# A change to a kernel

A Trainium2 kernel in Tile for eight cores. Each change is traced through the code before it is run; then its result is given, and at the end why.

## The inputs

From the reference program:

~~~python
D_MODEL = 1024
BATCH = 1
SEQ = 1024
DEPTH = 2
N_MIX = 2
N_RWKV = (DEPTH + 1) // 2
N_ATTN = DEPTH // 2
N_VRES = max(N_RWKV - 1, 0)
RWKV_HEAD = 64
RWKV_HEADS = D_MODEL // RWKV_HEAD
DECAY_LORA = 64
ICLR_LORA = 64
VRES_LORA = 32
GATE_LORA = 128
GN_EPS = 64e-5
HEAD_DIM = 64
N_Q_HEADS = D_MODEL // HEAD_DIM
N_KV_HEADS = 4
GROUP = N_Q_HEADS // N_KV_HEADS
QKV_DIM = (N_Q_HEADS + 2 * N_KV_HEADS) * HEAD_DIM
WINDOW = 128
BLOCK = 128
ROPE_THETA = 500000.0
ROPE_DIM = HEAD_DIM // 4
D_FF = ((8 * D_MODEL // 3 + 255) // 256) * 256
RMS_EPS = 1e-6
kernel_name = "hybrid_rwkv7_swa_sink_swiglu_sandwich"
_drawn_inputs = setup_float32
def setup_float32(seed: int = 0) -> dict:
    key = jax.random.key(0)
    ks = iter(jax.random.split(key, 40))
    D, H, N = D_MODEL, RWKV_HEADS, RWKV_HEAD
    nrm = lambda shape, scale: scale * jax.random.normal(next(ks), shape, jnp.float32)
    return {
        "x": nrm((BATCH, SEQ, D), 1.0),
        "norm_g": 1.0 + nrm((DEPTH, 4, D), 0.05),
        "rwkv_x_mix": jax.random.uniform(next(ks), (N_RWKV, 6, D), jnp.float32),
        "rwkv_w_rkv": nrm((N_RWKV, 3, D, D), D ** -0.5),
        "rwkv_w0": jax.random.uniform(next(ks), (N_RWKV, D), jnp.float32, -6.5, -1.5),
        "rwkv_w1": nrm((N_RWKV, D, DECAY_LORA), D ** -0.5),
        "rwkv_w2": nrm((N_RWKV, DECAY_LORA, D), 0.1 * DECAY_LORA ** -0.5),
        "rwkv_a0": nrm((N_RWKV, D), 0.1),
        "rwkv_a1": nrm((N_RWKV, D, ICLR_LORA), D ** -0.5),
        "rwkv_a2": nrm((N_RWKV, ICLR_LORA, D), 0.5 * ICLR_LORA ** -0.5),
        "rwkv_v0": 1.0 + nrm((N_VRES, D), 0.1),
        "rwkv_v1": nrm((N_VRES, D, VRES_LORA), D ** -0.5),
        "rwkv_v2": nrm((N_VRES, VRES_LORA, D), 0.5 * VRES_LORA ** -0.5),
        "rwkv_g1": nrm((N_RWKV, D, GATE_LORA), D ** -0.5),
        "rwkv_g2": nrm((N_RWKV, GATE_LORA, D), GATE_LORA ** -0.5),
        "rwkv_k_k": 0.85 + nrm((N_RWKV, D), 0.05),
        "rwkv_k_a": 1.0 + nrm((N_RWKV, D), 0.05),
        "rwkv_r_k": -0.04 + nrm((N_RWKV, H, N), 0.05),
        "rwkv_lnx_w": 1.0 + nrm((N_RWKV, D), 0.05),
        "rwkv_lnx_b": nrm((N_RWKV, D), 0.02),
        "rwkv_w_o": nrm((N_RWKV, D, D), D ** -0.5),
        "attn_w_qkv": nrm((N_ATTN, D, QKV_DIM), D ** -0.5),
        "attn_b_qkv": nrm((N_ATTN, QKV_DIM), 0.02),
        "attn_sinks": nrm((N_ATTN, N_Q_HEADS), 1.0),
        "attn_w_o": nrm((N_ATTN, N_Q_HEADS * HEAD_DIM, D), (N_Q_HEADS * HEAD_DIM) ** -0.5),
        "attn_b_o": nrm((N_ATTN, D), 0.02),
        "ffn_w_gate_up": nrm((DEPTH, D, 2 * D_FF), D ** -0.5),
        "ffn_w_down": nrm((DEPTH, D_FF, D), D_FF ** -0.5),
    }
def setup_float32(seed=0):
    import zlib
    import numpy as np
    out = dict(_drawn_inputs(seed))
    spreads = {}
    factors = {'rwkv_w1': 8.0, 'rwkv_w2': 8.0, 'attn_sinks': 6.84}
    for name, (base, spread) in spreads.items():
        noise = np.random.default_rng([zlib.crc32(name.encode()), seed]).standard_normal(out[name].shape)
        drawn = base * np.exp(spread * noise) if base else spread * noise
        out[name] = __import__('jax').numpy.asarray(drawn.astype(out[name].dtype))
    for name, factor in factors.items():
        out[name] = (out[name] * factor).astype(out[name].dtype)
    return out
def setup_inputs():
    return {k: jnp.asarray(v).astype(jnp.bfloat16) for k, v in setup_float32(0).items()}
~~~

## The kernel

This version passes the check below. Parts that the changes do not touch are left out, as marked.

~~~python
import numpy as np
import ml_dtypes
import concourse.bass as bass
import concourse.tile as tile
from concourse import mybir
from concourse.replica_groups import PhysicalAddress, get_dma_mask_from_physical, logical_to_physical_core_id
from concourse.kernels.custom_comms.mesh import tile_mesh_allgather_device, tile_mesh_alltoall_device
BF = mybir.dt.bfloat16
F32 = mybir.dt.float32
ACT = mybir.ActivationFunctionType
ALU = mybir.AluOpType
AX = mybir.AxisListType
GROUPS = [list(range(8))]
C8 = ("core_a", "core_b", "hbm")
P = 128
# ... lines 16 to 20 left out
REF = REXP * float(np.log(2.0))
C0 = -0.5 * float(np.exp(-0.5))
def input_shard_spec():
    return {
        "rwkv_w0": (None, C8),
        "rwkv_a0": (None, C8),
        "rwkv_k_k": (None, C8),
        "rwkv_k_a": (None, C8),
        "rwkv_lnx_w": (None, C8),
        "rwkv_lnx_b": (None, C8),
        "rwkv_w2": (None, None, C8),
        "rwkv_a2": (None, None, C8),
        "rwkv_g2": (None, None, C8),
        "rwkv_r_k": (None, C8, None),
    }
def _consts():
    s = np.arange(128)[:, None]
    t = np.arange(128)[None, :]
    eye = (s == t).astype(np.float32)
# ... lines 40 to 46 stand in the diff
    sm = np.ones((128, 512), np.float32)
    sm[:, ::128] = 0.0
    cols.append(sm)
    hs = np.zeros((128, 2), np.float32)
    hs[:64, 0] = 1
    hs[64:, 1] = 1
    cols.append(hs)
    return np.concatenate(cols, axis=1).astype(ml_dtypes.bfloat16)
def _shift():
    t = np.arange(128)
    out = np.zeros((128, 384), np.float32)
    out[t, t] = 1
    out[t, 128 + t] = -1
    out[t[:-1], 128 + t[1:]] = 1
    out[:, 256:384] = 1
    return out.astype(ml_dtypes.bfloat16)
def _rope():
    pos = np.arange(1024, dtype=np.float32)
    inv = (np.float32(500000.0) ** (-np.arange(0, 16, 2, dtype=np.float32) / np.float32(16.0))).astype(np.float32)
    ang = (pos[:, None] * inv[None, :]).astype(np.float32)
    c, s = np.cos(ang), np.sin(ang)
    return np.concatenate([c, c, s, s], axis=1).astype(np.float32)
def _amask():
    q = np.arange(128)[:, None]
    kj = np.arange(256)[None, :]
    rel = q + 128 - kj
    band = (rel >= 0) & (rel < 128)
    out = np.zeros((8, 128, 256), np.float32)
    for c in range(8):
        ok = band & ((c > 0) | (kj >= 128))
        out[c] = np.where(ok, 0.0, -1e30)
    return out.astype(ml_dtypes.bfloat16)
def kernel(tc, ins, outs):
    nc = tc.nc
    V, S, G, T, SY = nc.vector, nc.scalar, nc.gpsimd, nc.tensor, nc.sync
    def act(out, in_, func=ACT.Copy, **kw):
        return S.activation(out, in_, func, **kw)
    cst_d = nc.inline_tensor(_consts(), "cst_tab")
    sh_d = nc.inline_tensor(_shift(), "shift_tab")
    rope_d = nc.inline_tensor(_rope(), "rope_tab")
    pmt = np.ones((1024, 1), np.float32)
# ... lines 88 to 90 left out
    pid = SY.partition_id()
# ... lines 92 to 94 left out
    with es:
        cp = es.enter_context(tc.sbuf_pool(name="cp", bufs=1))
        wpA = es.enter_context(tc.sbuf_pool(name="wpA", bufs=NWA))
        psA_cm = tc.psum_pool(name="psA", bufs=4)
        psA = psA_cm.__enter__()
        pp_cm = tc.psum_pool(name="ps1", bufs=4)
        ps1 = pp_cm.__enter__()
        def pbank(dt=F32):
            return ps1.tile([P, 512 if dt == F32 else 1024], dt, name="pj", tag="pj")
        bk = {"p": psA}
        def cbank(dt=F32):
            return bk["p"].tile([P, 512 if dt == F32 else 1024], dt, name="cj", tag="cj")
        NCST = 128 * 12 + 512 + 2
        cst = cp.tile([P, NCST], BF, name="cst")
        IDN = cst[:, 0:128]
        NDG = cst[:, 128:256]
        GM = cst[:, 256:768]
        M8 = cst[:, 768:896]
        LV = {b: cst[:, 896 + 128 * i: 1024 + 128 * i] for i, b in enumerate((8, 16, 32, 64))}
        BON = cst[:, 1408:1536]
        SCM = cst[:, 1536:2048]
        HS = cst[:, 2048:2050]
        wk_cm = tc.sbuf_pool(name="wk", bufs=1)
        wk = wk_cm.__enter__()
        wa2 = wk.tile([P, 128], BF, name="wa2")
        g2 = wk.tile([P, 128], BF, name="g2")
        prf = wk.tile([P, 12], F32, name="prf")
        Sbd = [wk.tile([P, 128], BF, name=f"Sbd{c}") for c in range(8)]
        Abd = [wk.tile([P, 128], BF, name=f"Abd{c}") for c in range(8)]
        ysend = wk.tile([P, 8, 128], BF, name="ysend")
        outs_h = []
        for hf in range(2):
            outs_h.append(dict(
                bt=wk.tile([P, 512], BF, name=f"bt{hf}"),
                kt=wk.tile([P, 512], BF, name=f"kt{hf}"), ar=wk.tile([P, 4, 2, 128], BF, name=f"ar{hf}"),
                gt=wk.tile([P, 512], BF, name=f"gt{hf}"), bv=wk.tile([P, 512], BF, name=f"bv{hf}"),
                eC=wk.tile([P, 4], F32, name=f"eC{hf}"), pC=wk.tile([P, 4], F32, name=f"pC{hf}")))
        pre_cm = tc.sbuf_pool(name="pre", bufs=1, side="right")
        pre = pre_cm.__enter__()
        rkvT = [pre.tile([P, 8, 128], BF, name=f"rkvT{i}") for i in range(2)] + [wk.tile([P, 8, 128], BF, name="vT")]
        for hf in range(2):
            outs_h[hf]["v"] = rkvT[2][:, 4 * hf:4 * hf + 4, :].rearrange("p c t -> p (c t)")
        lor = pre.tile([P, 8, 256], BF, name="lor")
        hp_cm = tc.sbuf_pool(name="hp", bufs=1, side="right")
        hp = hp_cm.__enter__()
        xp_cm = tc.sbuf_pool(name="xp", bufs=1, side="right")
        xp = xp_cm.__enter__()
        xo = cp.tile([P, D], BF, name="xo")
        SY.dma_start(out=xo[:], in_=x[0, bass.ds(pid * 128, 128), :])
        gnt = xp.tile([P, 8], BF, name="gnt")
        S.dma_start(out=gnt[:], in_=ins["norm_g"][0, 0, :].rearrange("(p k) -> p k", k=8))
        mixt = xp.tile([P, 6, 8], BF, name="mixt")
        S.dma_start(out=mixt[:], in_=ins["rwkv_x_mix"][0].rearrange("j (p k) -> p j k", k=8))
        xpT = xp.tile([P, 8], BF, name="xpT")
        SY.dma_start(out=xpT[:], in_=x[0, bass.ds((pid * 128 + 1023) % 1024, 1), :].rearrange("o (p k) -> p (o k)", k=8))
        sht = xp.tile([P, 384], BF, name="sht")
        S.dma_start(out=sht[:], in_=sh_d[:])
        pmk = xp.tile([P, 1], F32, name="pmk")
        SY.dma_start(out=pmk[:], in_=pm_d[bass.ds(pid * 128, 128), :])
        raws = {}
        for j in (3, 4, 5):
            w_ = 128 if j == 5 else 64
            r_ = xp.tile([P, 8, w_], BF, name=f"raw{j}")
            SY.dma_start(out=r_[:], in_=ins[{3: "rwkv_w1", 4: "rwkv_a1", 5: "rwkv_g1"}[j]][0].rearrange("(p k) n -> p k n", k=8))
            raws[j] = r_
        wrkv = [None] * 3
        def ldw(j, hs, after=None):
            if wrkv[j] is None:
                wrkv[j] = wpA.tile([P, 8, D], BF, name="w", tag="w")
            src = ins["rwkv_w_rkv"][0, j].rearrange("(p k) n -> p k n", k=8)
            for h in hs:
                cs = slice(512 * h, 512 * h + 512)
                if after is not None:
                    G.tensor_copy(wrkv[j][0:1, 0, 512 * h:512 * h + 1], after)
                SY.dma_start(out=wrkv[j][:, :, cs], in_=src[:, :, cs])
        ldw(1, (0, 1))
        ldw(0, (0,))
        prm = xp.tile([P, 7], BF, name="prm")
        for i, n in enumerate(["rwkv_w0", "rwkv_a0", "rwkv_k_k", "rwkv_k_a", "rwkv_lnx_w", "rwkv_lnx_b"]):
            SY.dma_start(out=prm[:, i:i + 1], in_=ins[n].rearrange("o p -> p o"))
# ... lines 175 to 180 stand in the diff
        def slot(pool):
            w = pool.tile([P, 8, D], BF, name="w", tag="w")
            if gate["ap"] is not None:
                G.tensor_copy(w[0:1, 0, 0:1], gate["ap"])
                G.tensor_copy(w[0:1, 0, 512:513], gate["ap"])
            return w
        def ld_rows(pool, src, r0, nt):
            w = slot(pool)
            SY.dma_start(out=w[:, 0:nt, :], in_=src[r0:r0 + nt * 128, :].rearrange("(k p) n -> p k n", p=P))
            return w
        def ld_gu(pool, l, n):
            w = slot(pool)
            wd = 512 if n < 5 else 256
            src = ins["ffn_w_gate_up"][l].rearrange("(k p) n -> p k n", k=8)
            SY.dma_start(out=w[:, :, 0:wd], in_=src[:, :, n * 512:n * 512 + wd])
            SY.dma_start(out=w[:, :, 512:512 + wd], in_=src[:, :, FF + n * 512:FF + n * 512 + wd])
            return w
        def ld_qkv(pool, c0, cn):
            w = slot(pool)
            src = ins["attn_w_qkv"][0].rearrange("(k p) n -> p k n", k=8)
            SY.dma_start(out=w[:, :, 0:cn], in_=src[:, :, c0:c0 + cn])
# ... lines 202 to 210 left out
        state = {"next": 0}
        def prefetch(pool):
            if state["next"] < len(jobs):
                queue.append((jobs[state["next"]](pool), pool))
                state["next"] += 1
        freed = []
        def take():
            w, pool = queue.pop(0)
            freed.append(pool)
# ... lines 220 to 228 left out
        G.memset(nh[:], -0.5)
# ... lines 230 to 242 left out
        def scl(j, ks, eng):
            o, w_ = {3: (0, 64), 4: (64, 64), 5: (128, 128)}[j]
            for k in ks:
                if eng is S:
                    act(WL[:, k, o:o + w_], raws[j][:, k, :], ACT.Copy, scale=mixf[:, j, k:k + 1])
# ... lines 248 to 250 left out
        def mix(j, on_pool=False):
            t_ = xp.tile([P, 8, 128], BF, name=f"xd{j}")
            m_ = (pre if j == 2 else xp).tile([P, 8, 128], BF, name=f"xm{j}")
            (G if on_pool else V).tensor_tensor(t_[:], hx[:, :, 1, :], mixt[:, j, :].unsqueeze(2).to_broadcast([P, 8, 128]), ALU.mult)
            V.tensor_tensor(m_[:], t_[:], hx[:, :, 0, :], ALU.add)
            xm[j] = m_
        def oproj_(j, nw=0, half=None):
# ... lines 258 to 260 left out
            for h in range(2) if half is None else (half,):
# ... lines 262 to 265 left out
                if h == 0:
                    for _ in range(nw):
# ... lines 268 to 270 left out
        cc = ccm.__enter__()
# ... lines 272 to 275 left out
        mcm.__enter__()
        pw0 = pbank()
        for _ in range(12):
# ... lines 279 to 289 left out
        V.tensor_tensor(rsx[:, 0:1], ssx[:, 0:1], ssx[:, 1:2], ALU.add)
        V.tensor_copy(rsx[:, 1:2], px_[:, 0:1])
        V.tensor_scalar(rsx[:], rsx[:], 1.0 / D, 1e-6, ALU.mult, ALU.add)
        G.tensor_tensor(rsx[:], rsx[:], nh[:, 0:2], ALU.pow)
        scl(5, range(4), G)
# ... lines 295 to 301 left out
        for _ in range(8):
            T.matmul(pw0[:], wu0[:, 0:128], wu0[:], start=True, stop=True)
        for i in range(4):
            ph = pbank()
            for q in range(2):
                k = 2 * i + q
                T.matmul(ph[:, q * 256:q * 256 + 256], hb[:].rearrange("t (p k) -> t k p", k=8)[:, k, :], sht[:, 0:256], start=True, stop=True)
            if i in (0, 2):
                V.tensor_tensor(hx[:, 2 * i:2 * i + 2, :, :].rearrange("p k a t -> p k (a t)"), ph[:].rearrange("p (k f) -> p k f", k=2), gnt[:, 2 * i:2 * i + 2].unsqueeze(2).to_broadcast([P, 2, 256]), ALU.mult)
            else:
                for q in range(2):
                    k = 2 * i + q
                    act(hx[:, k, :, :].rearrange("p a t -> p (a t)"), ph[:, q * 256:q * 256 + 256], ACT.Copy, scale=gnf[:, k:k + 1])
        V.tensor_tensor(hx[:, :, 1, 0], hx[:, :, 1, 0], xg[:], ALU.add)
# ... lines 316 to 320 left out
        for k in range(8):
            T.matmul(pl[0][0:64, 0:128], raws[3][:, k, :], hx[:, k, 0, :], start=(k == 0), stop=False, skip_group_check=True)
        for k in range(8):
            T.matmul(pl[0][64:128, 0:128], raws[4][:, k, :], hx[:, k, 0, :], start=(k == 0), stop=False, skip_group_check=True)
# ... lines 325 to 330 left out
        V.tensor_scalar(prf[:, 9:10], prm[:, 3:4], -0.5, 1.0, ALU.mult, ALU.add)
# ... lines 332 to 334 left out
        bonr = wk.tile([P, 128], BF, name="bonr")
        V.tensor_scalar(bonr[:], BON, rkp, None, ALU.mult)
        a2a(1)
        for k in range(8):
            T.matmul(pl[0][:, 0:128], WL[:, k, 0:128], hx[:, k, 1, :], start=False, stop=(k == 7), skip_group_check=True)
        for k in range(8):
            T.matmul(pl[1][:, 0:128], WL[:, k, 128:256], hx[:, k, 1, :], start=False, stop=(k == 7))
        act(mine[:, 0:128], pl[0][:, 0:128], ACT.Copy)
        act(mine[0:64, 0:128], pl[0][0:64, 0:128], ACT.Tanh)
        thg = xp.tile([P, 128], BF, name="thg")
        act(thg[:], pl[1][:, 0:128], ACT.Tanh, scale=0.5)
        V.tensor_scalar(mine[:, 128:256], thg[:], 0.5, 0.5, ALU.mult, ALU.add)
# ... lines 347 to 350 left out
        for _ in range(4):
# ... lines 352 to 354 left out
        mcm.__exit__(None, None, None)
        ng8 = xp.tile([8, D], BF, name="ng8")
        SY.dma_start(out=ng8[:], in_=ins["norm_g"].rearrange("l n d -> (l n) d"))
        gT = cp.tile([P, 8, 8], F32, name="gT")
        pgT = pbank(BF)
        for k in range(8):
            T.transpose(pgT[:, k * 8:(k + 1) * 8], ng8[:, k * 128:(k + 1) * 128], IDN[0:8, 0:8])
        act(gT[:].rearrange("p k n -> p (k n)"), pgT[:, 0:64])
        for c in range(8):
            G.memset(Sbd[c][:], 0.0)
            G.memset(Abd[c][:], 0.0)
        sf0 = wk.tile([P, 64], F32, name="sf0")
        V.memset(sf0[:], 0.0)
        sb0 = wk.tile([P, 64], BF, name="sb0")
# ... lines 369 to 371 left out
        xxs = {b: [wk.tile([P, 2, 128], BF, name=f"xx{b}_{i}") for i in range(4)] for b in (8, 16, 32)}
        def preset(ts):
            for t_ in ts:
                G.tensor_copy(t_[:], IDN.unsqueeze(1).to_broadcast([P, 2, 128]))
        def h1(shape, dt, name, bufs=1):
            return hp.tile(shape, dt, name=name, bufs=bufs)
        H = [dict(), dict()]
        def half(j, hf):
            return rkvT[j][:, 4 * hf:4 * hf + 4, :].rearrange("p c t -> p (c t)")
        def ksqr(hf):
            ksq = h1([P, 512], BF, "ksq", 2)
            act(ksq[:], half(1, hf), ACT.Square, scale=kkp)
            H[hf]["ksq"] = ksq
        def kss(hf):
            ksq = H[hf]["ksq"]
# ... lines 387 to 391 left out
            G.tensor_tensor(rk8[:], rk8[:], nh[:, 0:8], ALU.pow)
            H[hf]["rk8"] = rk8
        def rkb_(hf):
            rk8 = H[hf]["rk8"]
            rkb = h1([P, 8, 64], BF, "rkb", 2)
            V.tensor_copy(rkb[:], rk8[:].unsqueeze(2).to_broadcast([P, 8, 64]))
            H[hf]["rkb"] = rkb
        def lora(hf, fin=True):
# ... lines 400 to 404 left out
            act(lg[:], pz[:], ACT.Tanh, scale=0.5, bias=w0h)
            tha = h1([P, 512], BF, "tha", 2)
            act(tha[:], pa[:], ACT.Tanh, scale=0.5, bias=a0h)
            hold["tha"] = tha
            H[hf].update(tha=tha, lg=lg)
            if fin:
                lga(hf)
        def lga(hf):
            lg = H[hf]["lg"]
            act(lg[:], lg[:], ACT.Identity, scale=C0, bias=rb[:, 2:3])
        def scan(hf):
            lg = H[hf]["lg"]
            lc = h1([P, 512], F32, "lc", 2)
            V.tensor_tensor_scan(lc[:], SCM, lg[:], 0.0, ALU.mult, ALU.add)
            H[hf].update(lc=lc)
        def kkn_(hf):
            rkb = H[hf]["rkb"]
            prs = pbank()
            for j in range(4):
                T.matmul(prs[:, j * 128:(j + 1) * 128], rkb[:, 2 * j:2 * j + 2, :].rearrange("p a b -> p (a b)"), IDN, start=True, stop=True)
            kkn = h1([P, 512], BF, "kkn", 2)
            V.scalar_tensor_tensor(kkn[:], half(1, hf), kkp, prs[:], ALU.mult, ALU.mult)
            H[hf]["kkn"] = kkn
        def um(hf):
            tha = H[hf]["tha"]
            u_ = h1([P, 512], BF, "u_", 2)
            V.tensor_scalar(u_[:], tha[:], 0.5, 0.5, ALU.mult, ALU.add)
            m_ = h1([P, 512], BF, "m_", 2)
            V.tensor_scalar(m_[:], tha[:], kc2, kc1, ALU.mult, ALU.add)
            H[hf].update(u=u_, m=m_)
        def exps(hf):
            A = outs_h[hf]
            lc = H[hf]["lc"]
            ep = h1([P, 4, 129], BF, "ep", 2)
            G.memset(ep[:, :, 0:1], float(2.0 ** REXP))
            lc3 = lc[:].rearrange("p (c t) -> p c t", c=4)
            em = h1([P, 512], BF, "em", 2)
            act(em[:], lc[:], ACT.Exp, scale=-1.0, bias=rb[:, 1:2])
            act(ep[:, :, 1:129], lc3, ACT.Exp, bias=rb[:, 0:1])
# ... lines 444 to 458 stand in the diff
        def bonus(hf):
            A = outs_h[hf]
            rkk = h1([P, 512], BF, "ksq", 2)
            G.tensor_tensor(rkk[:], half(0, hf), H[hf]["k"][:], ALU.mult)
            pb = pbank()
            T.matmul(pb[:], bonr[:], rkk[:], start=True, stop=True)
            V.tensor_tensor(A["bv"][:], A["v"], pb[:], ALU.mult)
            pg = pbank()
            T.matmul(pg[:], g2[:], lor[:, 4 * hf:4 * hf + 4, 128:256], start=True, stop=True)
            act(A["gt"][:], pg[:])
        idb = IDN.unsqueeze(1).to_broadcast([P, 2, 128])
        def bc2(m):
            return m.unsqueeze(1).to_broadcast([P, 2, 128])
        def flat(t_):
            n = len(t_.shape)
            return t_[:].rearrange("p a b -> p (a b)" if n == 3 else "p a b c -> p (a b c)")
        C = [dict() for _ in range(8)]
# ... lines 476 to 505 stand in the diff
                for h in range(2):
                    T.transpose(pd[:, h * 128:(h + 1) * 128], dt[:, h, :], IDN)
                dd = h5()
                nc.any.tensor_copy(flat(dd), pd[:, 0:256])
                C[j]["dd"] = dd
            yield
            for j in js:
                dt, dd = C[j]["dt"], C[j]["dd"]
                p1 = bank_()
                for h in range(2):
                    T.matmul(p1[:, h * 256:h * 256 + 128], dt[:, h, :], dd[:, h, :], start=True, stop=True)
                    T.matmul(p1[:, h * 256 + 128:h * 256 + 256], dd[:, h, :], dt[:, h, :], start=True, stop=True)
                d2 = t4()
                nc.any.tensor_copy(flat(d2), p1[:])
                C[j]["d2"] = d2
            yield
            for j in js:
                idt, d2 = C[j]["idt"], C[j]["d2"]
                p2 = bank_()
                for h in range(2):
                    o = h * 256
                    T.matmul(p2[:, o:o + 128], IDN, idt[:, h, :], start=True, stop=False)
                    T.matmul(p2[:, o:o + 128], d2[:, h, 0, :], idt[:, h, :], start=False, stop=True)
                    T.matmul(p2[:, o + 128:o + 256], IDN, IDN, start=True, stop=False)
                    T.matmul(p2[:, o + 128:o + 256], d2[:, h, 1, :], d2[:, h, 0, :], start=False, stop=True)
                bd4 = t4()
                nc.any.tensor_copy(flat(bd4), p2[:])
                C[j]["bd4"] = bd4
            yield
# ... lines 535 to 542 stand in the diff
                G.tensor_scalar(dg[:], IDN, O(j, "eC")[:, j % 4:j % 4 + 1], None, ALU.mult)
                tp = bank_()
                T.matmul(tp[:, 0:128], O(j, "v")[:, SL[j]], IDN, start=True, stop=True)
                T.matmul(tp[:, 128:256], O(j, "bt")[:, SL[j]], dg[:], start=True, stop=True)
                T.matmul(tp[:, 256:384], O(j, "kt")[:, SL[j]], dg[:], start=True, stop=True)
                T.matmul(tp[:, 384:512], O(j, "ar")[:, j % 4, 0, :], NDG, start=True, stop=True)
                tk = ck.tile([P, 5, 128], BF, name="tk")
                nc.any.tensor_copy(tk[:, 0:4, :].rearrange("p a k -> p (a k)"), tp[:])
                C[j]["tk"] = tk
            yield
            for j in js:
                bd4 = C[j]["bd4"]
                p3 = bank_()
                for h in range(2):
                    T.matmul(p3[:, h * 128:h * 128 + 128], bd4[:, h, 0, :], bd4[:, h, 1, :], start=True, stop=True)
                    T.matmul(p3[:, 256 + h * 128:h * 128 + 384], bd4[:, h, 1, :], bd4[:, h, 0, :], start=True, stop=True)
                tt = ck.tile([P, 2, 2, 128], BF, name="T")
                nc.any.tensor_copy(flat(tt), p3[:])
                C[j]["tt"] = tt
            yield
            for j in js:
# ... lines 564 to 570 stand in the diff
                def blk(ap, par):
                    return ap.rearrange("p (n o b) -> p n o b", o=2, b=b)[:, :, par, :]
                def out(ap):
                    return ap.rearrange("p (n b) -> p n b", b=b)
                for j in js:
                    tt = C[j]["tt"]
                    px = bank_()
                    if b < 64:
                        xx = xxs[b][j % 4]
                        for h in range(2):
                            o = out(px[:, h * 64:h * 64 + 64])
                            T.matmul(o, IDN, blk(IDN, 0), start=True, stop=False)
                            T.matmul(o, C[j][b][:, h, :], blk(tt[:, 0, h, :], 0), start=False, stop=True)
                        nc.any.tensor_copy(blk(xx[:].rearrange("p h t -> p (h t)"), 0), out(px[:, 0:128]))
# ... lines 585 to 591 stand in the diff
                    tt, xx = C[j]["tt"], C[j]["xx"]
                    pn = bank_()
                    if b < 64:
                        for h in range(2):
                            T.matmul(out(pn[:, h * 64:h * 64 + 64]), tt[:, 1, h, :], blk(xx[:, h, :], 0), start=True, stop=True)
                            T.matmul(out(pn[:, 128 + h * 64:h * 64 + 192]), xx[:, h, :], blk(tt[:, 1, h, :], 1), start=True, stop=True)
                        for q in range(2):
                            nc.any.tensor_copy(blk(tt[:, q].rearrange("p h t -> p (h t)"), q), out(pn[:, 128 * q:128 * q + 128]))
                    else:
                        for h in range(2):
                            T.matmul(pn[0:64, h * 64:h * 64 + 64], xx[64:128, h * 64:h * 64 + 64], tt[64:128, 1, h, 64:128], start=True, stop=True)
                        nc.any.tensor_copy(tt[0:64, 1, :, 64:128], pn[0:64, 0:128].rearrange("p (h t) -> p h t", h=2))
            yield
            for j in js:
                tt, tk = C[j]["tt"], C[j]["tk"]
                pw = bank_()
                for h in range(2):
                    T.matmul(pw[:, h * 128:(h + 1) * 128], tt[:, 1, h, :], tk[:, 3:5, 64 * h:64 * h + 64], start=True, stop=True)
                wu = ck.tile([P, 2, 2, 64], BF, name="wu")
                nc.any.tensor_copy(flat(wu), pw[:, 0:256])
                C[j]["wu"] = wu
            yield
            for j in js:
                g, tk, wu = (C[j][n] for n in ("g", "tk", "wu"))
                pq = bank_()
                for h in range(2):
                    T.matmul(pq[64 * h:64 * h + 64, 0:64], wu[:, h, 0, :], tk[:, 1, 64 * h:64 * h + 64], start=True, stop=True)
                for h in range(2):
# ... lines 620 to 626 stand in the diff
        def carry(js, ck):
            for c in js:
                if c == 7:
                    continue
                tk, wu = C[c]["tk"], C[c]["wu"]
                pC = O(c, "pC")[:, c % 4:c % 4 + 1]
                pst = cbank()
                for h in range(2):
                    ph = slice(64 * h, 64 * h + 64)
                    T.matmul(pst[ph, 0:64], tk[:, 2, ph], tk[:, 0, ph], start=True, stop=False, skip_group_check=True)
                    T.matmul(pst[ph, 0:64], tk[:, 1, ph], wu[:, h, 1, :], start=False, stop=False, skip_group_check=True)
                T.matmul(pst[:, 0:64], Abd[c][:], chain["sb"][:], start=False, stop=True, skip_group_check=True)
                sb = ck.tile([P, 64], BF, name="sbf")
                V.scalar_tensor_tensor(sb[:], chain["sf"][:], pC, pst[:, 0:64], ALU.mult, ALU.add)
                sf = ck.tile([P, 64], F32, name="sf")
                V.scalar_tensor_tensor(sf[:], chain["sf"][:], pC, pst[:, 0:64], ALU.mult, ALU.add)
                for h in range(2):
                    ph = slice(64 * h, 64 * h + 64)
                    G.tensor_copy(Sbd[c + 1][ph, ph], sb[ph, :])
                chain["sf"], chain["sb"] = sf, sb
        def yout(js, ck):
            st = []
            for q in range(0, len(js), 2):
                py = cbank()
                for i in range(2):
                    c = js[q + i]
                    g, tk, wu, zt = (C[c][m] for m in ("g", "tk", "wu", "zt"))
                    T.matmul(py[:, i * 128:(i + 1) * 128], zt[:], Sbd[c][:], start=True, stop=False, skip_group_check=True)
# ... lines 655 to 662 stand in the diff
                    V.bn_stats(bs[:, i, :], py[:, 64 * i:64 * i + 64])
                for i in range(4):
                    V.bn_aggr(mv[:, i, :], bs[:, i, :])
                rg = ck.tile([P, 4], F32, name="rg", bufs=2)
                V.tensor_scalar(rg[:], mv[:, :, 1], 64e-5, None, ALU.add)
                G.tensor_tensor(rg[:], rg[:], nh[:, 0:4], ALU.pow)
                yc = ck.tile([P, 4, 64], BF, name="yc", bufs=2)
                V.tensor_tensor(yc[:], py[:, 0:256].rearrange("p (a k) -> p a k", k=64), mv[:, :, 0].unsqueeze(2).to_broadcast([P, 4, 64]), ALU.subtract)
                st.append((js[q], rg, yc))
            for c, rg, yc in st:
                V.tensor_tensor(yc[:], yc[:], rg[:].unsqueeze(2).to_broadcast([P, 4, 64]), ALU.mult)
                pyt = cbank(BF)
                for i in range(2):
                    T.transpose(pyt[:, i * 128:(i + 1) * 128], yc[:, 2 * i:2 * i + 2, :].rearrange("p a k -> p (a k)"), IDN)
                yl = ck.tile([P, 256], BF, name="yl", bufs=2)
                act(yl[:], pyt[:, 0:256], ACT.Identity, scale=lnw, bias=lnb)
# ... lines 679 to 684 stand in the diff
        with tc.manual_schedule(engines={mybir.EngineType.PE, mybir.EngineType.Pool, mybir.EngineType.DVE, mybir.EngineType.Activation}):
            ksqr(0)
            ksqr(1)
            kss(0)
            kss(1)
            preset(xxs[8])
            lora(0)
            um(0)
            rkb_(0)
            oproj_(0, half=0)
            scan(0)
            kkn_(0)
            lora(1, False)
            exps(0)
# ... lines 699 to 720 stand in the diff
            ccm.__exit__(None, None, None)
            gate["ap"] = ksend[2][0:1, 7, 0:1]
            for _ in range(NWA):
                prefetch(wpA)
            gate["ap"] = None
            G.tensor_copy(gbc[0:1, :, 0:1], ksend[2][0:1, 4:8, 0:1])
            for i, (l, n) in enumerate(((0, 1), (0, 3), (1, 1), (1, 3))):
                SY.dma_start(out=gbc[:, i, :], in_=ins["norm_g"][l, n:n + 1, :].to_broadcast([P, D]))
        gbc = cp.tile([P, 4, D], BF, name="gbc")
        rope2 = cp.tile([P, 2, 16], F32, name="rope2")
        SY.dma_start(out=rope2[:].rearrange("p a b -> p (a b)"), in_=rope_d[bass.ds(pid * 128, 128), :])
        amask = cp.tile([P, 256], BF, name="amask")
# ... lines 733 to 744 stand in the diff
        pre_cm.__exit__(None, None, None)
        pp_cm.__exit__(None, None, None)
        psB_cm = tc.psum_pool(name="psB", bufs=4, reuse_waits="tile")
# ... lines 748 to 754 stand in the diff
        while not done:
            done = next(sA, "end") == "end"
            next(sB)
        carry([0, 1, 2, 3], ckA)
        next(sB, None)
        next(sB, None)
        yout([0, 1], ckA)
        next(sB, None)
        next(sB, None)
        yout([2, 3], ckA)
        for _ in sB:
            pass
        bk["p"] = psB
        carry([4, 5, 6, 7], ckB)
        yout([4, 5, 6, 7], ckB)
        yT = cp.tile([P, 8, 128], BF, name="yT")
        tile_mesh_alltoall_device(tc, yT[:], ysend[:], replica_groups=GROUPS)
        ckB_cm.__exit__(None, None, None)
        ckA_cm.__exit__(None, None, None)
        wk_cm.__exit__(None, None, None)
        psB_cm.__exit__(None, None, None)
        psA_cm.__exit__(None, None, None)
        pw_ = es.enter_context(tc.psum_pool(name="pw", bufs=1, reuse_waits="tile"))
        ps = es.enter_context(tc.psum_pool(name="ps", bufs=7, reuse_waits="tile"))
        junk = pw_.tile([P, 512], F32, name="junk")
        def warm(n, src):
            for _ in range(n):
                T.matmul(junk[:], IDN, src, start=True, stop=True)
        def bank(dt=F32):
            return ps.tile([P, 512 if dt == F32 else 1024], dt, name="pst", tag="ps")
        wpC = es.enter_context(tc.sbuf_pool(name="wpC", bufs=NWC, reuse_waits="tile"))
        for _ in range(NWC):
            prefetch(wpC)
        ap_ = es.enter_context(tc.sbuf_pool(name="tp", bufs=1, reuse_waits="tile"))
        tp2 = es.enter_context(tc.sbuf_pool(name="tp2", bufs=2, reuse_waits="tile"))
        brow = ap_.tile([1, 1024], BF, name="brow")
        SY.dma_start(out=brow[:], in_=ins["attn_b_o"][0:1, :])
        bqk = ap_.tile([P, 1536], BF, name="bqk")
        SY.dma_start(out=bqk[:], in_=ins["attn_b_qkv"][0:1, :].to_broadcast([P, 1536]))
        one = ap_.tile([1, 128], BF, name="one")
        V.memset(one[:], 1.0)
        def rms(pp):
            ss = tp2.tile([P, 2], F32, name="ss")
            sc = ap_.tile([P, D], BF, name="sc")
            for n in range(2):
                act(sc[:, n * 512:(n + 1) * 512], pp[n][:], ACT.Square, scale=1.0 / 32.0, accum_out=ss[:, n:n + 1])
            r = tp2.tile([P, 1], F32, name="rstd")
            V.tensor_scalar(r[:], ss[:, 0:1], ss[:, 1:2], 1e-6, ALU.add, ALU.add)
            G.tensor_tensor(r[:], r[:], nh[:, 0:1], ALU.pow)
            return r, sc
        def post(pp, gi, xin, xinb, xname, gp):
            r, sc = rms(pp)
            tmp = ap_.tile([P, D], BF, name="tmp")
            for n in range(2):
                cs = slice(n * 512, (n + 1) * 512)
                V.scalar_tensor_tensor(tmp[:, cs], pp[n][:], r[:], gbc[:, gi, cs], ALU.mult, ALU.mult)
            hTt = ap_.tile([P, 8, 128], BF, name="hTt")
            pts_ = [bank(), bank()]
            for k in range(8):
                T.matmul(pts_[k // 4][:, (k % 4) * 128:(k % 4) * 128 + 128], xinb[:, k * 128:(k + 1) * 128], IDN, start=(k % 4 == 0), stop=False, skip_group_check=True)
            warm(3, sc[:, 0:512])
            warm(2, sc[:, 512:1024])
            for n in range(2):
                pt = pts_[n]
                for i in range(4):
                    k = 4 * n + i
                    T.matmul(pt[:, i * 128:(i + 1) * 128], tmp[:, k * 128:(k + 1) * 128], IDN, start=False, stop=True, skip_group_check=True)
                if n == 0:
                    V.tensor_tensor(hTt[:, 0:4, :], pt[:].rearrange("p (k t) -> p k t", k=4), gT[:, 0:4, gp].unsqueeze(2).to_broadcast([P, 4, 128]), ALU.mult)
                else:
                    for i in range(4):
                        act(hTt[:, 4 + i, :], pt[:, i * 128:(i + 1) * 128], ACT.Copy, scale=gT[:, 4 + i, gp:gp + 1])
            xn = ap_.tile([P, D], F32, name=xname)
            V.tensor_tensor(xn[:, 0:512], tmp[:, 0:512], xin[:, 0:512], ALU.add)
            V.tensor_tensor(xn[:, 512:1024], tmp[:, 512:1024], xin[:, 512:1024], ALU.add)
            s2 = tp2.tile([P, 4], F32, name="s2")
            sc = ap_.tile([P, D], BF, name="sc")
            act(sc[:], xn[:], ACT.Square, scale=1.0 / 32.0, accum_out=s2[:, 0:1])
            V.tensor_scalar(s2[:, 0:1], s2[:, 0:1], 1e-6, None, ALU.add)
            G.tensor_tensor(s2[:, 1:2], s2[:, 0:1], nh[:, 0:1], ALU.pow)
            xb = ap_.tile([P, D], BF, name="xb")
            G.tensor_copy(xb[:], xn[:])
            return xn, xb, hTt, s2
        def ffn(hTt, s2, l, extra=None):
            fcm = tc.sbuf_pool(name=f"ff{l}", bufs=2, reuse_waits="tile")
            fp = fcm.__enter__()
            V.tensor_scalar(s2[:, 2:3], s2[:, 1:2], 0.5, None, ALU.mult)
            V.tensor_scalar(s2[:, 3:4], s2[:, 1:2], s2[:, 2:3], None, ALU.mult)
            aT = fp.tile([P, 22, 128], BF, name="aT", bufs=1)
            t2s = [None] * 6
            def tr(n):
                wd = 512 if n < 5 else 256
                pt = bank(BF)
                for i in range(wd // 128):
                    T.transpose(pt[:, i * 128:(i + 1) * 128], t2s[n][:, i * 128:(i + 1) * 128], IDN)
                act(aT[:, n * 4:n * 4 + wd // 128, :].rearrange("p a t -> p (a t)"), pt[:, 0:wd])
            for n in range(6):
# ... lines 852 to 861 left out
                act(th[:, 0:wd], pgt[:, 0:wd], ACT.Tanh, scale=s2[:, 2:3])
                t2 = fp.tile([P, 512], BF, name="t2", bufs=3)
                V.scalar_tensor_tensor(th[:, 0:wd], th[:, 0:wd], 1.0, pgt[:, 0:wd], ALU.add, ALU.mult)
# ... lines 865 to 869 left out
            wd_ = [take() for _ in range(3)]
# ... lines 871 to 877 left out
            fcm.__exit__(None, None, None)
# ... lines 879 to 888 left out
        acm = tc.sbuf_pool(name="at", bufs=1, reuse_waits="tile")
        at = acm.__enter__()
# ... lines 891 to 895 left out
        G.memset(snd[:, 256:516].rearrange("p (v e) -> p v e", e=65)[:, :, 64:65], 1.0)
# ... lines 897 to 905 left out
        def rope_(t, nh_):
            cb = rope2[:, 0].unsqueeze(1).to_broadcast([P, nh_, 16])
            sb_ = rope2[:, 1].unsqueeze(1).to_broadcast([P, nh_, 16])
            rt = at.tile([P, 2, 8, 16], F32, name="ropet", bufs=2)
# ... lines 910 to 912 left out
            V.tensor_tensor(t[:, :, 8:16], rt[:, 0, 0:nh_, 8:16], rt[:, 1, 0:nh_, 0:8], ALU.add)
# ... lines 914 to 938 left out
        def score(v):
            hs, kc = heads(v)
# ... lines 941 to 1075 left out
        r, _ = rms(pd)
# ... lines 1077 to 1081 left out
        for q, cs in enumerate(qs):
# ... lines 1083 to 1086 left out
        with tc.collective(replica_groups=GROUPS, shared_outs=[fin[:]], sems=NQ) as cf:
            for arm in tc.SwitchCoreId([mybir.EngineType.Pool], n=128):
# ... lines 1089 to 1095 left out
                for q, cs in enumerate(qs):
                    if rank == 0:
                        cf.wait_inc(cf.sems[q], sum(m.bit_count() for m in masks[1:]), acquire=[fin[:, 1:8, cs]])
                    else:
                        cf.remote_dma(fin[:, rank, cs], xb[:, cs], remote_sem=cf.sems[q], pid=to.pnc, routing_id=to.rid, dma_engine_mask=masks[rank])
        for q, cs in enumerate(qs):
            if q % 2 == 0:
                hs = slice(256 * q, 256 * q + 512)
                SY.dma_start(out=og[:, 0, hs], in_=xb[:, hs])
            SY.dma_start(out=og[:, 1:8, cs], in_=fin[:, 1:8, cs])
~~~

## The check

Each version is built for the chip and then run in the instruction-level simulator with its race detector on. The run must end, and the outputs must be finite and agree with the reference within bounds. A version can fail by a data race, a semaphore race, a deadlock, NaN or inf, wrong values, a read of memory that it has not written, or a refusal by the build. The simulator fills memory that was never written with NaN and refuses most reads of bytes that still belong to an earlier tile. Tile gives a tile its slot at its first write; tiles of one tag take their slots in the order in which the code first writes them, while other ready work may be reordered; a deadlock over slots is found when the kernel is built.

## Change 1, to the kernel above

~~~diff
--- before.py
+++ after.py
@@ -40,7 +40,7 @@
     strict = -(s < t).astype(np.float32)
     incl = (s <= t).astype(np.float32)
     cols = [eye, -(2.0 ** -REXP) * eye, strict, incl, strict, incl]
-    cols.append((s // 8 == t // 8).astype(np.float32))
+    cols.append(((s // 8 == t // 8) & (s < t)).astype(np.float32))
     for b in (8, 16, 32, 64):
         cols.append(((t // b) % 2 == 1).astype(np.float32) * (s // b == t // b - 1))
     cols.append((s // 64 == t // 64).astype(np.float32))
@@ -175,6 +175,7 @@
         SY.dma_start(out=prm[:, 6:7], in_=ins["rwkv_r_k"][0].flatten().rearrange("(p o) -> p o", o=1))
         SY.dma_start(out=cst[:, 1408:NCST], in_=cst_d[:, 1408:NCST])
         SY.dma_start(out=cst[:, 0:128], in_=cst_d[:, 0:128])
+        SY.dma_start(out=cst[:, 768:896], in_=cst_d[:, 768:896])
         SY.dma_start(out=wa2[0:64, :], in_=ins["rwkv_w2"][0])
         SY.dma_start(out=wa2[64:128, :], in_=ins["rwkv_a2"][0])
         gate = {"ap": None}
@@ -444,15 +445,17 @@
             act(A["eC"][:], lc3[:, :, 127], ACT.Exp, bias=rb[:, 0:1])
             act(A["pC"][:], lc3[:, :, 127], ACT.Exp)
             H[hf].update(em=em, ep=ep)
-        def kb(hf):
+        def kb1(hf):
             A = outs_h[hf]
-            u_, m_, kkn, em, ep = (H[hf][n] for n in ("u", "m", "kkn", "em", "ep"))
+            u_, kkn, em, ep = (H[hf][n] for n in ("u", "kkn", "em", "ep"))
+            V.tensor_tensor(u_[:], kkn[:], u_[:], ALU.mult)
+            V.tensor_tensor(A["bt"][:], u_[:], em[:], ALU.mult)
+            V.tensor_tensor(A["ar"][:, :, 0, :], kkn[:].rearrange("p (c t) -> p c t", c=4), ep[:, :, 0:128], ALU.mult)
+        def kb2(hf):
+            m_, em = (H[hf][n] for n in ("m", "em"))
             k_ = h1([P, 512], BF, "k_", 2)
             V.tensor_tensor(k_[:], half(1, hf), m_[:], ALU.mult)
-            V.tensor_tensor(u_[:], kkn[:], u_[:], ALU.mult)
-            V.tensor_tensor(A["bt"][:], u_[:], em[:], ALU.mult)
-            V.tensor_tensor(A["kt"][:], k_[:], em[:], ALU.mult)
-            V.tensor_tensor(A["ar"][:, :, 0, :], kkn[:].rearrange("p (c t) -> p c t", c=4), ep[:, :, 0:128], ALU.mult)
+            V.tensor_tensor(outs_h[hf]["kt"][:], k_[:], em[:], ALU.mult)
             H[hf]["k"] = k_
         def arr(hf):
             V.tensor_tensor(outs_h[hf]["ar"][:, :, 1, :], rkvT[0][:, 4 * hf:4 * hf + 4, :], H[hf]["ep"][:, :, 1:129], ALU.mult)
@@ -476,30 +479,26 @@
         SL = [slice(j % 4 * 128, j % 4 * 128 + 128) for j in range(8)]
         def O(j, n):
             return outs_h[j // 4][n]
-        def solve(js, ck, pool):
+        def solve(js, cks, pool, alloc=None):
             def bank_(dt=F32):
                 return pool.tile([P, 512 if dt == F32 else 1024], dt, name="cj", tag="cj")
             def h5():
                 return ck.tile([P, 2, 128], BF, name="h5", bufs=12)
             def t4():
                 return ck.tile([P, 2, 2, 128], BF, name="tt", bufs=6)
+            ck = cks.get("p")
             for j in js:
-                g = ck.tile([P, 2, 4, 128], BF, name="g")
-                C[j]["g"] = g
+                g0, dt, idt = alloc() if alloc else (ck.tile([P, 2, 128], BF, name="g0"), h5(), h5())
+                gp = bank_()
                 for h in range(2):
                     hs = slice(64 * h, 64 * h + 64)
-                    gp = bank_()
-                    rhs = O(j, "ar")[hs, j % 4, :, :].rearrange("p a t -> p (a t)")
-                    T.matmul(gp[:, 0:256], O(j, "bt")[hs, SL[j]], rhs, start=True, stop=True)
-                    T.matmul(gp[:, 256:512], O(j, "kt")[hs, SL[j]], rhs, start=True, stop=True)
-                    V.tensor_tensor(g[:, h].rearrange("p a t -> p (a t)"), gp[:], GM, ALU.mult)
-                dt = h5()
-                V.tensor_tensor(dt[:], g[:, :, 0, :], bc2(M8), ALU.mult)
-                idt = h5()
+                    T.matmul(gp[:, h * 128:h * 128 + 128], O(j, "bt")[hs, SL[j]], O(j, "ar")[hs, j % 4, 0, :], start=True, stop=True)
+                act(flat(g0), gp[:, 0:256], ACT.Copy, scale=-1.0)
+                V.tensor_tensor(dt[:], g0[:], bc2(M8), ALU.mult)
                 V.tensor_tensor(idt[:], dt[:], idb, ALU.add)
-                C[j].update(dt=dt, idt=idt)
-                yield
+                C[j].update(dt=dt, idt=idt, g0=g0)
             yield
+            ck = cks["p"]
             for j in js:
                 dt = C[j]["dt"]
                 pd = bank_(BF)
@@ -535,8 +534,18 @@
             for b in (8, 16, 32):
                 for j in js:
                     gb = ck.tile([P, 2, 128], BF, name="gb8") if b == 8 else h5()
-                    (V if b < 32 else G).tensor_tensor(gb[:], C[j]["g"][:, :, 0, :], bc2(LV[b]), ALU.mult)
+                    (V if b < 32 else G).tensor_tensor(gb[:], C[j]["g0"][:], bc2(LV[b]), ALU.mult)
                     C[j][b] = gb
+            yield
+            for j in js:
+                g = ck.tile([P, 2, 3, 128], BF, name="g")
+                C[j]["g"] = g
+                for h in range(2):
+                    hs = slice(64 * h, 64 * h + 64)
+                    gp = bank_()
+                    T.matmul(gp[:, 0:128], O(j, "bt")[hs, SL[j]], O(j, "ar")[hs, j % 4, 1, :], start=True, stop=True)
+                    T.matmul(gp[:, 128:384], O(j, "kt")[hs, SL[j]], O(j, "ar")[hs, j % 4, :, :].rearrange("p a t -> p (a t)"), start=True, stop=True)
+                    V.tensor_tensor(g[:, h].rearrange("p a t -> p (a t)"), gp[:, 0:384], GM[:, 128:512], ALU.mult)
             yield
             for j in js:
                 dg = ck.tile([P, 128], BF, name="dg", bufs=2)
@@ -564,7 +573,7 @@
                 tk = C[j]["tk"]
                 pnv = bank_()
                 for h in range(2):
-                    T.matmul(pnv[:, h * 64:(h + 1) * 64], C[j]["g"][:, h, 2, :], tk[:, 0, 64 * h:64 * h + 64], start=True, stop=True)
+                    T.matmul(pnv[:, h * 64:(h + 1) * 64], C[j]["g"][:, h, 1, :], tk[:, 0, 64 * h:64 * h + 64], start=True, stop=True)
                 nc.any.tensor_copy(tk[:, 4, :], pnv[:, 0:128])
             for b in (8, 16, 32, 64):
                 yield
@@ -585,7 +594,7 @@
                     else:
                         xx = ck.tile([P, 128], BF, name="x64")
                         for h in range(2):
-                            T.matmul(px[64:128, h * 64:h * 64 + 64], C[j]["g"][0:64, h, 0, 64:128], tt[0:64, 0, h, 0:64], start=True, stop=True)
+                            T.matmul(px[64:128, h * 64:h * 64 + 64], C[j]["g0"][0:64, h, 64:128], tt[0:64, 0, h, 0:64], start=True, stop=True)
                         nc.any.tensor_copy(xx[64:128], px[64:128, 0:128])
                     C[j]["xx"] = xx
                 for j in js:
@@ -620,7 +629,7 @@
                     act(Abd[j][64 * h:64 * h + 64, 64 * h:64 * h + 64], pq[64 * h:64 * h + 64, 0:64])
                 pz2 = bank_()
                 for h in range(2):
-                    T.matmul(pz2[64 * h:64 * h + 64, 0:128], wu[:, h, 0, :], g[:, h, 1, :], start=True, stop=True)
+                    T.matmul(pz2[64 * h:64 * h + 64, 0:128], wu[:, h, 0, :], g[:, h, 0, :], start=True, stop=True)
                 zt = ck.tile([P, 128], BF, name="zt")
                 V.scalar_tensor_tensor(zt[:], O(j, "ar")[:, j % 4, 1, :], float(2.0 ** -REXP), pz2[:, 0:128], ALU.mult, ALU.add)
                 C[j]["zt"] = zt
@@ -655,8 +664,8 @@
                     for h in range(2):
                         ph = slice(64 * h, 64 * h + 64)
                         po_ = slice(i * 128 + 64 * h, i * 128 + 64 * h + 64)
-                        T.matmul(py[:, po_], g[:, h, 1, :], wu[:, h, 1, :], start=False, stop=False, skip_group_check=True)
-                        T.matmul(py[:, po_], g[:, h, 3, :], tk[:, 0, ph], start=False, stop=True, skip_group_check=True)
+                        T.matmul(py[:, po_], g[:, h, 0, :], wu[:, h, 1, :], start=False, stop=False, skip_group_check=True)
+                        T.matmul(py[:, po_], g[:, h, 2, :], tk[:, 0, ph], start=False, stop=True, skip_group_check=True)
                 bs = ck.tile([P, 4, 6], F32, name="bs", bufs=2)
                 mv = ck.tile([P, 4, 2], F32, name="mv", bufs=2)
                 for i in range(4):
@@ -679,6 +688,13 @@
                 o = SL[c].start
                 V.tensor_tensor(yl[:], yl[:], O(c, "bv")[:, o:o + 256], ALU.add)
                 V.tensor_tensor(ysend[:, c:c + 2, :].rearrange("p c t -> p (c t)"), yl[:], O(c, "gt")[:, o:o + 256], ALU.mult)
+        ckd = {}
+        gA = [wk.tile([P, 3, 2, 128], BF, name=f"gA{i}") for i in range(4)]
+        gAi = iter(gA)
+        def allocA():
+            t_ = next(gAi)
+            return t_[:, 0], t_[:, 1], t_[:, 2]
+        sA = solve([0, 1, 2, 3], ckd, psA, allocA)
         def wm(n):
             for _ in range(n):
                 T.matmul(pw0[:], wu0[:, 0:128], wu0[:], start=True, stop=True)
@@ -699,22 +715,25 @@
             oproj_(0, half=1)
             a2a(0)
             preset(xxs[16] + xxs[32])
-            SY.dma_start(out=cst[:, 128:1408], in_=cst_d[:, 128:1408])
+            SY.dma_start(out=cst[:, 128:768], in_=cst_d[:, 128:768])
+            SY.dma_start(out=cst[:, 896:1408], in_=cst_d[:, 896:1408])
             SY.dma_start(out=g2[:], in_=ins["rwkv_g2"][0])
             cc.wait_inc(cc.sems[0], inc[0], acquire=[rkvT[0][:]])
-            kb(0)
+            kb1(0)
+            next(sA)
             lga(1)
             rkb_(1)
             um(1)
             scan(1)
             kkn_(1)
+        xp_cm.__exit__(None, None, None)
+        ckA_cm = tc.sbuf_pool(name="ckA", bufs=4, reuse_waits="tile")
+        ckA = ckA_cm.__enter__()
+        ckd["p"] = ckA
+        next(sA)
+        next(sA)
+        def vlate():
             oproj_(2, half=0)
-            arr(0)
-        exps(1)
-        kb(1)
-        arr(1)
-        xp_cm.__exit__(None, None, None)
-        def vlate():
             oproj_(2, half=1)
             a2a(2)
             cc.wait_inc(cc.sems[2], inc[2], acquire=[rkvT[2][:]])
@@ -733,12 +752,14 @@
         SY.dma_start(out=amask[:], in_=am_d[bass.ds(pid, 1), :, :].rearrange("o p f -> p (o f)"))
         sinkb = cp.tile([P, 16], BF, name="sinkb")
         SY.dma_start(out=sinkb[:], in_=ins["attn_sinks"][0:1, :].to_broadcast([P, 16]))
-        ckA_cm = tc.sbuf_pool(name="ckA", bufs=4, reuse_waits="tile")
-        ckA = ckA_cm.__enter__()
-        sA = solve([0, 1, 2, 3], ckA, psA)
-        for _ in range(5):
-            next(sA)
+        exps(1)
+        kb2(0)
+        kb1(1)
+        arr(0)
+        kb2(1)
+        arr(1)
         vlate()
+        next(sA)
         bonus(0)
         bonus(1)
         hp_cm.__exit__(None, None, None)
@@ -748,7 +769,7 @@
         ckB_cm = tc.sbuf_pool(name="ckB", bufs=4, side="right", reuse_waits="tile")
         psB = psB_cm.__enter__()
         ckB = ckB_cm.__enter__()
-        sB = solve([4, 5, 6, 7], ckB, psB)
+        sB = solve([4, 5, 6, 7], {"p": ckB}, psB)
         for _ in range(3):
             next(sA, None)
         done = False
~~~

### Trace

1. The diff, hunk by hunk.
   - `_consts`: M8 becomes block-diagonal and strictly upper.
   - Loads: a DMA of `cst[:, 768:896]` is added early, and the later `128:1408` load is split into `128:768` and `896:1408`.
   - `kb` is split into `kb1` (bt, ar slot 0) and `kb2` (k_, kt).
   - `solve(js, cks, pool, alloc)`: the first stage makes `g0`, `dt`, `idt` from one `gp` bank (tag "cj") per chunk. The 3-slot `g` is made in a later stage.
   - Indices of `g` move 2→1, 1→0 and 3→2, and `x64` reads `g0`.
   - `gA`: four `[P,3,2,128]` tiles in `wk`, handed out by `allocA`; `sA` is created early.
   - Schedule: `next(sA)` enters the manual section. `oproj_(2, half=0)` moves into `vlate`, and `exps(1)`, `kb2`, `kb1(1)` and `arr` move past the `xp` exit.
   - `sB` takes `{"p": ckB}`.

2. Are the mask values still right? Before, `g` slot 0 was gp times `strict = -(s < t)`, and `dt` was that times the 8-block mask. Now `act(flat(g0), gp[:, 0:256], ACT.Copy, scale=-1.0)` gives −gp, and M8 supplies `s < t`. LV masks need `s // b == t // b - 1`, so s < t already. `x64` takes rows 0:64 and columns 64:128, also s < t. The lower triangle of `g0` is the same product that the old PSUM tile held before its mask. The algebra agrees.

3. Does GM match the three slots? GM is cst 256:768, holding strict, incl, strict, incl. `GM[:, 128:512]` is incl, strict, incl. The new gp columns are bt·ar1 (0:128), kt·ar0 (128:256) and kt·ar1 (256:384). `pnv` wants kt·ar0, now slot 1. `pz2` and the first `yout` product want bt·ar1, slot 0. The second `yout` product wants kt·ar1, slot 2. All three agree.

4. Is every part of cst written before it is read? The loads cover 0:128, 128:768, 768:896, 896:1408 and 1408:NCST without a gap. The first M8 read is `V.tensor_tensor(dt[:], g0[:], bc2(M8), ALU.mult)`, traced after the early load. Closed by `cst_d[:, 768:896]`.

5. Does the generator find its names? For A, `ck = cks.get("p")` is None, but `alloc()` is used and nothing touches `ck` before the yield. `ckd["p"] = ckA` precedes the next call, which runs `ck = cks["p"]`. For B, the pool is present from the start. `g0` from `t_[:, 0]` is a `[P,2,128]` view, so `flat` takes its three-dimensional branch.

6. Yield counts. Segments: g0 1, dd 2, d2 3, bd4 4, gb 5, g 6, tk 7, tt 8, pnv 9, b=8..64 10 to 13, wu 14, zt 15. A has run 7 before the loop (1 + 2 + 1 + 3), B has run none. Trip 1 runs A8 and B1; trip 6 runs A13 and B6; trip 8 runs A15, which ends, and B8, which yields. The bare `next(sB)` therefore never raises. Segment 15 of B runs in the later `for _ in sB: pass`.

7. Slots. h5 in A: 4 dd + 8 gb (16 and 32) = 12 of 12, no reuse. In B: 8 + 4 = 12, then eight gb reuse slots among those of dt, dd and idt, whose last reads (p1, p2) are traced earlier. `g` and B's `g0` have four each for four chunks. Space: `wk` grows by 4 × 1536 = 6144 bytes and `ckA` loses 2048. NWA and several tiles are hidden, so no total can be formed.

8. Moved reads. `arr(0)` and `kb2(0)` precede A6, which reads ar slot 1 and kt. `vlate` precedes A7, which reads v. `bonus` reads `k`, set by both `kb2` calls. `exps(1)` now reads `rb` after the `xp` exit; the line that allocates `rb` is left out, so this stays undecided. `oproj_(2, half=0)` reads xm[2], which lies in `pre`, still open.

9. PSUM in stage 1. The old loop had `gp = bank_()` inside `for h in range(2)`, so each h wrote its own bank. The new line stands above the loop. Chunk j=0:
   - h=0: `hs` = 0:64, so lhsT and rhs start at partition 0, row tile (0, 0), K=64; output gp[:, 0:128], all 128 partitions.
   - h=1: `hs` = 64:128, row tile (64, 0), K=64; output gp[:, 128:256], all 128 partitions.
   
   Both outputs lie in one 2 KiB bank (bytes 0 to 511 and 512 to 1023) and in all four quadrants. No other PE instruction stands between them.

10. Does anything hold the second matmul back? The Trainium skill, on TensorE, says matmuls in different row groups run concurrently, starting about 4 ns apart. In PSUM, it says different row tiles may not access the same bank at the same time, that software must synchronize them, and that such writes into one bank × quadrant raise the collision error at 4 or more fp32 columns. Here there are 128. Disjoint columns do not help. Tile gives two TensorE instructions queue order only, which does not cover different row tiles. The manual schedule adds no wait. Chunks j=1 to 3 repeat it, and so does B with chunks 4 to 7.

11. Do other matmul pairs share this pattern? The new `g` stage keeps `gp = bank_()` inside the h loop, one bank per row tile. In `x64`, both h read rows 0:64, the same row tile. The following `pn` reads rows 64:128 for both h. `pq`, `pz2` and `pst` use K=128. Only the stage-1 `gp` mixes row tiles in one bank.

12. Weighing. The arithmetic, indices, loads and stage counts hold. The pool of `rb` and the space are undecidable from the print. The shared `gp` bank is certain on every schedule and met at the first `next(sA)`. The forecast is a PSUM bank conflict between two unordered TensorE writes, reported as a data race.

Verdict before the run: it fails with a data race (chance of passing: 9 in 100).

### Result

The version failed with a data race.

~~~text
concourse.bass_interp.WorkerRaceCondition: Worker process crashed during simulation: 1 (exit code 1), 2 (exit code 1), 3 (exit code 1), 4 (exit code 1), 5 (exit code 1), 6 (exit code 1), 7 (exit code 1), 8 (exit code 1)
Worker 1 raised bass_rust.PsumBankConflict: PSUM bank conflict (core 0): PE WRITE(cj_651) and the earlier PE WRITE(cj_651) both use PSUM bank 0, partitions 0-31, and nothing orders them: the earlier instruction is PE instruction #452 and engine PE is only synchronized with PE instructions through #386. PSUM collision: two Tensor Engine matmuls from different row tiles (stationary operands at SBUF partitions 0 and 64, tiling mode 64x128) write the same PSUM bank quadrant (partitions 0-127 and 0-127) without ordering. The PE array runs different row tiles of one tiling mode concurrently; on trn2 [cut]
Prior Instruction I-652 :  PE Matmult wait:S[DVE_88]>=55 out=[dt.float32@cj_651_set:[[512, 128], [1, 128]]] in=[dt.bfloat16@ar0_134_set:[[1024, 64], [1, 128]], dt.bfloat16@bt0_132_set:[[512, 64], [1, 128]]] start_tensor_calc=True stop_tensor_calc=True tile_size=(64, 128) tile_position=(0, 0) ldweights=False  layer=timed_kernel
Current Instruction I-653 :  PE Matmult out=[dt.float32@cj_651_set+128:[[512, 128], [1, 128]]] in=[dt.bfloat16@ar0_134_set+65536:[[1024, 64], [1, 128]], dt.bfloat16@bt0_132_set+32768:[[512, 64], [1, 128]]] start_tensor_calc=True stop_tensor_calc=True tile_size=(64, 128) tile_position=(64, 0) ldweights=False  update:S[PE_88]+=2 layer=timed_kernel
Prior Instruction Traceback:
File "kernel.py", line 723, in kernel
next(sA)
File "kernel.py", line 495, in solve
T.matmul(gp[:, h * 128:h * 128 + 128], O(j, "bt")[hs, SL[j]], O(j, "ar")[hs, j % 4, 0, :], start=True, stop=True)
~~~

## Trying a fix

Step 9 found this, with step 10 on the missing order: I-652 at tile position (0, 0) and I-653 at (64, 0), both from line 495, write `cj_651` in bank 0 unordered. Each `h` needs its own bank and its own evacuation. Step 11 finds no second pair. The message is cut after "on trn2".

~~~diff
--- before.py
+++ after.py
@@ -490,9 +490,9 @@
             for j in js:
                 g0, dt, idt = alloc() if alloc else (ck.tile([P, 2, 128], BF, name="g0"), h5(), h5())
-                gp = bank_()
                 for h in range(2):
                     hs = slice(64 * h, 64 * h + 64)
-                    T.matmul(gp[:, h * 128:h * 128 + 128], O(j, "bt")[hs, SL[j]], O(j, "ar")[hs, j % 4, 0, :], start=True, stop=True)
-                act(flat(g0), gp[:, 0:256], ACT.Copy, scale=-1.0)
+                    gp = bank_()
+                    T.matmul(gp[:, 0:128], O(j, "bt")[hs, SL[j]], O(j, "ar")[hs, j % 4, 0, :], start=True, stop=True)
+                    act(g0[:, h, :], gp[:, 0:128], ACT.Copy, scale=-1.0)
                 V.tensor_tensor(dt[:], g0[:], bc2(M8), ALU.mult)
                 V.tensor_tensor(idt[:], dt[:], idb, ALU.add)
~~~

Each bank now receives one row tile, and a reused bank waits for the `act` that empties it. Stage 1 takes eight `cj` tiles over four slots instead of four, but every tile is emptied before the next is written in program order, so no slot deadlock arises. The failing version had already built, which speaks for its space and pool lifetimes. What remains is a fault later in the moved schedule that the stop at instruction 452 hid. Chance of passing: 80 in 100.

The patched version passed the check.

The patch cures the fault: each bank of stage 1 now holds one row tile, and no order is added beyond the waits for bank reuse. It gives up the single bank and single evacuation per chunk, so stage 1 takes eight `cj` tiles and eight `act` calls instead of four each. A separate bank for each `h` is one cure; a wait between the two matmuls would be another. The stop came at I-653, the later matmul; PE instruction #452 is the earlier of the two. The run confirms that the moved schedule passes too; the patched version was not run on a chip.

## Why change 1 failed

The rule is in the Trainium skill, on TensorE and on PSUM: different row tiles run concurrently but may not access one PSUM bank at the same time, and software must synchronize them. Tile gives the two matmuls queue order only, which is not enough across row tiles, and disjoint columns of the bank do not help. Before the change, `gp = bank_()` inside `for h in range(2)` gave each row tile its own bank. The skill records a measured collision error at 4 or more fp32 columns; these writes have 128.

The trace in hindsight. The forecast was right, and steps 9 and 10 decided it. The space total and the pool of `rb` rested on left-out lines. The failing version was built and reached the simulator, so the space was not refused. The patched version ran to the end and passed, so the later read of `rb` in `exps(1)` did no harm, wherever `rb` is allocated.

To carry over. When a change lets matmuls from different row tiles of one tiling mode write one PSUM tile, for example K=64 operands at partitions 0 and 64, check that no bank quadrant receives two of these row tiles without a wait or an explicit drain between them, even at disjoint columns.
